# A change to a kernel

A Trainium2 kernel in raw Bass. Each change is traced through the code before it is run; then its result is given, and at the end why.

## The inputs

From the reference program:

~~~python
D_MODEL = 1024
BATCH = 1
SEQ = 512
DEPTH = 2
D_MIX = D_MODEL
D_CONV = D_MIX // 4
D_LRU = D_MIX // 4
D_ATTN = D_MIX // 2
CONV_KERNEL = 31
LRU_HEADS = 4
LRU_HEAD_DIM = D_LRU // LRU_HEADS
LRU_CONV = 4
LRU_C = 8.0
HEAD_DIM = 64
N_Q_HEADS = D_ATTN // HEAD_DIM
N_KV_HEADS = 2
GQA_REP = N_Q_HEADS // N_KV_HEADS
KV_DIM = N_KV_HEADS * HEAD_DIM
WINDOW = 128
BLOCK = 128
REL_BUCKETS = 32
REL_MAX_DIST = 128
D_FF = 2816
ALPHA = (2.0 * DEPTH) ** 0.25
BETA = (8.0 * DEPTH) ** -0.25
LN_EPS = 1e-5
D_IN = 2 * D_CONV + 2 * D_LRU + D_ATTN + 2 * KV_DIM
DEPTH_2 = 1
CTX_LEN = 256
GRID_W = 64
CHUNK = 128
ROWS_PER_CHUNK = CHUNK // GRID_W
EPS = 1e-6
SSD_HEAD_DIM = 64
SSD_HEADS = D_MODEL // SSD_HEAD_DIM
SSD_WIDTH = SSD_HEADS * SSD_HEAD_DIM
SSD_GROUPS = 4
SSD_STATE = 128
SSD_CONV = 3
DT_MIN = 0.001
DT_MAX = 0.1
GN = SSD_GROUPS * SSD_STATE
N_XBC = SSD_WIDTH + 2 * GN
N_SCAN = N_XBC + 2 * SSD_HEADS
MLP_WIDTH = D_MODEL
MLP_GROUP_DIM = 128
N_EXPERTS = 16
def setup_inputs(seed=0):
    out = dict(first_inputs(seed))
    for name, value in second_inputs(seed + 1).items():
        if name != "x":
            out[name + "_2"] = value
    return out
def setup_inputs(seed=0):
    import zlib
    import numpy as np
    out = dict(_drawn_inputs(seed))
    spreads = {}
    factors = {'lru_bx': 8.0, 'attn_sinks': 6.59, 'c_ctx_2': 2.76, 'd_skip_2': 8.0}
    for name, (base, spread) in spreads.items():
        noise = np.random.default_rng([zlib.crc32(name.encode()), seed]).standard_normal(out[name].shape)
        drawn = base * np.exp(spread * noise) if base else spread * noise
        out[name] = __import__('jax').numpy.asarray(drawn.astype(out[name].dtype))
    for name, factor in factors.items():
        out[name] = (out[name] * factor).astype(out[name].dtype)
    return out
~~~

## The kernel

This version passes the check below. Parts that the changes do not touch are left out, as marked.

~~~python
import concourse.bass as bass
from concourse import mybir
from contextlib import ExitStack
import numpy as np
def first_block_program(nc, d, mem):
    f32 = mybir.dt.float32
    ALU, ACT, AX = mybir.AluOpType, mybir.ActivationFunctionType, mybir.AxisListType
    ALPHA = (2.0 * 2) ** 0.25
    L, KT, FT, T = 2, 8, 22, 512
    HEADS, WIN = 8, 128
    SLOTS, HT, HK = 4, T // 2, FT // 2
    ctx = ExitStack()
    with ctx:
        arena, psum, scratch = mem["arena"], mem["psum"], mem["scratch"]
        cursor = [0]
        def place(*shape):
            size = int(np.prod(shape))
            v = arena[:, cursor[0]:cursor[0] + size]
            cursor[0] += size
            assert cursor[0] <= mem["size"], cursor[0]
            if len(shape) == 2:
                return v.rearrange("p (a b) -> p a b", b=shape[1])
            if len(shape) == 3:
                return v.rearrange("p (a b c) -> p a b c", b=shape[1], c=shape[2])
            return v
# ... lines 26 to 28 left out
        ident = place(128)
# ... lines 30 to 33 left out
        ring = [place(2048) for _ in range(SLOTS)]
        wsum_at = cursor[0]
        wsum = [place(3 * 512) for _ in range(2)]
# ... lines 37 to 57 left out
        mx, nmx, esink, esum, rsum = (place(2, HEADS) for _ in range(5))
        hid_at = cursor[0]
        hid = place(7, HK, HT)
        blocks = [place(5, HT) for _ in range(2)]
# ... lines 62 to 68 left out
        r_gate, i_gate, decay, mult = (place(2, T) for _ in range(4))
# ... lines 70 to 73 left out
        prob = [place(HEADS, 2 * WIN) for _ in range(2)]
# ... lines 75 to 180 left out
        MIX = [("a", 0), ("g", 0), ("a", 1), ("g", 1), ("xb", 0), ("xb", 1), ("k", 0), ("q", 0),
# ... lines 182 to 187 left out
        def _(sp):
# ... lines 189 to 286 left out
        def _(pool):
# ... lines 288 to 295 left out
            pool.memset(ident, 0.0)
# ... lines 297 to 300 left out
            pool.affine_select(out=ident, in_=ident, compare_op=ALU.not_equal, fill=1.0, base=0,
# ... lines 302 to 327 left out
            def sum_tiles(l, n):
                for i in range(3):
# ... lines 330 to 336 left out
                    else:
                        for k in (2 * i, 2 * i + 1):
                            pool.drain()
                            last = pool.tensor_tensor(acc, acc, rT[:, k, :], ALU.add)
                last.then_inc(acc_ready, 1)
# ... lines 342 to 359 left out
        def _(pe):
# ... lines 361 to 363 left out
            for j, k in enumerate(NORM_ORDER):
                if j >= 2:
                    pe.wait_ge(x_ready, j - 1)
                for t in range(4):
                    mm = pe.transpose(bank(6 + j % 2)[:, t * 128:(t + 1) * 128],
                                      x_tok[:, t, k * 128:(k + 1) * 128], ident)
                mm.then_inc(x_tr, 1)
            def parameters():
                pe.wait_ge(rows_in, 16 * 11)
                pe.wait_ge(more_rows, 16 * (11 * (L - 1) + 9))
                for l in range(L):
                    pe.transpose(psum[:, 4, l * 132:l * 132 + 70], rows[0:70, 2 * l, :], ident[0:70, 0:70])
                    mm = pe.transpose(psum[:, 4, l * 132 + 70:l * 132 + 132], rows[0:62, 2 * l + 1, :],
                                      ident[0:62, 0:62])
                pe.transpose(psum[:, 4, 264:376], rows[0:112, 4, :], ident[0:112, 0:112])
                mm = pe.transpose(psum[:, 4, 376:424], rows[0:48, 5, :], ident[0:48, 0:48])
# ... lines 380 to 383 left out
            def keep_clock(b, n):
                for _ in range(n):
                    pe.matmul(bank(b), onesD, row_of.rearrange("p g c -> p (g c)"), start=True, stop=True)
# ... lines 387 to 389 left out
            def norm_stats(n):
# ... lines 391 to 400 left out
                keep_clock(at + 3, 2 if n % 3 == 1 else 4)
# ... lines 402 to 410 left out
                keep_clock(2 if n % 3 == 1 else 4 - at, 1)
# ... lines 412 to 416 left out
                keep_clock(2 if n % 3 == 1 else 4 - at, 9 if n == 5 else (1, 3, 3)[n % 3])
# ... lines 418 to 429 left out
            def ada_columns():
                pe.wait_ge(ada_rows_in, 64 * 24)
                for h in range(2):
                    for g in range(4):
                        mm = pe.matmul(psum[:, set_at(3, 0) + 1, 48 * h:48 * h + 48],
                                       ada_rows[0:48, g, h * 128:h * 128 + 128], ident[0:48, 0:48],
# ... lines 436 to 438 left out
            def products(b0, wv, sv, k, right, first, last, sums_of=None, only=None):
                left = ((0, 0, wv[:, 0, k, 0, :], B11), (0, HT, wv[:, 1, k, 0, :], B21),
# ... lines 441 to 443 left out
                for i, (b, c, w, x) in enumerate(left):
# ... lines 445 to 448 left out
                    mm = pe.matmul(psum[:, b0 + b, c:c + HT], w, right(x), start=(first and c == 0),
                                   stop=last, skip_group_check=True)
                return mm
            def fine_product(b0, w, extra, x, fine, first):
                w = w.rearrange("p f (d k c) -> p f d k c", d=2, c=128)
                extra = extra.rearrange("p s (k c) -> p s k c", c=128)
                for n in range(7):
                    for k in range(2):
                        left, right = ((w[:, 0, 1, k, :], x(2 + k, 0)), (extra[:, 1, k, :], fine[:, 2, k, :]),
# ... lines 458 to 460 left out
                        mm = pe.matmul(psum[:, b0 + n // 4, n % 4 * 128:n % 4 * 128 + 128], left, right,
# ... lines 462 to 470 left out
            def fine_unit(f, i):
                at, j, m = ffn_at(f), f * 10 + i - 1, (i + 1) % 2
                b0 = set_at(f, m)
                raw, _ = raw_of(at, i)
# ... lines 475 to 568 left out
            def turn(l, n, r0):
                if r0 == 0:
                    pe.wait_ge(prob_ready, l * 4 + n + 1)
                for r in (r0, r0 + 1):
# ... lines 573 to 578 left out
                    for h in (2 * r, 2 * r + 1):
                        for half in ((0, 1) if n else (1,)):
                            c = ((h % 2) * 2 + half) * 128
                            mm = pe.transpose(psum[:, 2 + r % 2, c:c + 128],
                                              prob[n][:, h, half * 128:half * 128 + 128], ident)
# ... lines 584 to 598 left out
            def mixer(l):
                def unit(n, j0=0, j1=KT):
                    kind, _ = MIX[n]
# ... lines 602 to 695 left out
        def _(act):
# ... lines 697 to 717 left out
            for j, k in enumerate(NORM_ORDER):
                act.wait_ge(x_tr, j + 1)
                act.copy(xT[:, k, :], bank(6 + j % 2)).then_inc(x_ready, 1)
# ... lines 721 to 744 left out
            def ffn(f):
                at = ffn_at(f)
                def first_product(to, g, b0):
                    act.wait_ge(unit_done, g + 1)
                    act.copy(to, psum[:, b0, 0:HT]).then_inc(first_ready, 1)
                def snapshot(to, b0):
                    act.copy(snaps[:, to, :], psum[:, b0:b0 + 2, :].rearrange("p b c -> p (b c)")[:, 0:896])\
                       .then_inc(snap_done, 1)
                def silu(i):
# ... lines 754 to 757 left out
                    gate, _ = gate_up(i)
# ... lines 759 to 762 left out
                for i in range(1, UP):
                    j, b0 = f * 10 + i - 1, set_at(f, (i + 1) % 2)
                    gate, up = gate_up(i)
                    if i == 1:
                        act.wait_ge(prod_done, 4 * j + 1)
                        act.copy(p5_of(i), bank(b0 + 3)).then_inc(snap_done, 1)
                        act.wait_ge(prod_done, 4 * j + 2)
                        snapshot(gate, b0)
                    else:
# ... lines 772 to 774 left out
                        act.copy(p5_of(i), bank(b0 + 3)).then_inc(snap_done, 1)
# ... lines 776 to 791 left out
                for q in range(4):
                    if q == 3:
                        early_squares(n)
                    else:
                        for j in (2 * q, 2 * q + 1):
# ... lines 797 to 800 left out
                            act.copy(ada_part, psum[:, b, 0:256]).then_inc(ada_out, 1)
                    first_product(blocks[q % 2][:, 4, :], at + 2 * UP + 4 * q + 3, set_at(f, q % 2))
                norm(n, f % 2 * 16)
            def exps(l, n):
                act.wait_ge(max_ready, l * 4 + n + 1)
                first = 0 if n else WIN
                for h in range(HEADS):
                    p = prob[n][:, h, first:]
                    act.activation(p, p, ACT.Exp, bias=nmx[:, n % 2, h:h + 1],
                                   accum_out=esum[:, n % 2, h:h + 1])
                act.activation(esink[:, n % 2, :], esink[:, n % 2, :], ACT.Exp).then_inc(exp_ready, 1)
            def copies(l, n):
                for r in range(4):
# ... lines 814 to 816 left out
                    act.copy(probT[:, 2 * r:2 * r + 2, first:, :], src[:, :, first:, :])\
                       .then_inc(pt_ready, 1)
            def output(l, n):
                act.wait_ge(o_done, l * 4 + n + 1)
                act.copy(yT[:, 4:8, n * 128:(n + 1) * 128],
                         psum[:, 1, :].rearrange("p (j q) -> p j q", q=128)).then_inc(o_used, 1)
            def mixer(l):
# ... lines 824 to 844 left out
                for t in range(2):
                    last = act.activation(i_gate[:, t, :], bank(6 + t), ACT.Sigmoid, bias=col(BX + t))
                last.then_inc(gates_ready, 1)
                put(9)
                act.drain()
                for t in range(2):
                    act.activation(decay[:, t, :], r_gate[:, t, :], ACT.Exp, scale=col(C8 + t))
                    last = act.activation(mult[:, t, :], r_gate[:, t, :], ACT.Tanh, scale=col(NC8 + t))
                last.then_inc(decay_ready, 1)
# ... lines 854 to 889 left out
        def _(dve):
# ... lines 891 to 1010 left out
            def coarse_first(at, i):
                raw, _ = raw_of(at, i)
# ... lines 1013 to 1016 left out
            def coarse_second(at, i):
                raw, _ = raw_of(at, i)
                dve.tensor_tensor(s2, s1, raw[:, 0, 0], ALU.subtract)
            def coarse_third(at, i):
                raw, _ = raw_of(at, i)
                dve.tensor_tensor(s4_of(i), raw[:, 0, 1], s2, ALU.subtract)
            def fine_sums(at, i, which):
                _, base = raw_of(at, i)
# ... lines 1025 to 1162 left out
            def taps(out, pad, n, w, bias, first=0, end=None):
                for c in range(first, n if end is None else end):
                    for t in range(2):
                        src = pad[:, t, c:c + T]
                        if c == 0:
                            last = dve.tensor_scalar(out[:, t, :], src, col(w + t), col(bias + t),
                                                     ALU.mult, ALU.add)
                        else:
                            last = dve.scalar_tensor_tensor(out=out[:, t, :], in0=src,
# ... lines 1172 to 1175 left out
                return last
# ... lines 1177 to 1283 left out
def second_mixer_program(nc, d, mem):
    f32 = mybir.dt.float32
    ALU, ACT, AX = mybir.AluOpType, mybir.ActivationFunctionType, mybir.AxisListType
    KT, T, C = 8, 512, 256
    NT, NC, CH = 4, 2, 128
# ... lines 1289 to 1292 left out
    with ctx:
        arena, psum = mem["arena"], mem["psum"]
        cursor = [0]
        def place(*shape):
            size = int(np.prod(shape))
            v = arena[:, cursor[0]:cursor[0] + size]
            cursor[0] += size
            assert cursor[0] <= mem["size"], cursor[0]
            if len(shape) == 2:
                return v.rearrange("p (a b) -> p a b", b=shape[1])
            if len(shape) == 3:
                return v.rearrange("p (a b c) -> p a b c", b=shape[1], c=shape[2])
            return v
# ... lines 1306 to 1308 left out
        ident = place(128)
        mod = place(49, 2)[:, 1:, :]
        params = place(160)
        ring = [place(2048) for _ in range(2)]
# ... lines 1313 to 1320 left out
        dt, dta, dt_y, dt_z, dt_q, dt_s = (place(6, 32) for _ in range(6))
# ... lines 1322 to 1341 left out
        state = [place(NT, 1024) for _ in range(2)]
        scan_at = cursor[0]
        df, db, cf, cb = (place(2, 4, CH) for _ in range(4))
        before = arena[:, scan_at:scan_at + 4096]
# ... lines 1346 to 1368 left out
        HT = T // 2
# ... lines 1370 to 1413 left out
        def _(sp):
# ... lines 1415 to 1489 left out
        def _(pool):
# ... lines 1491 to 1532 left out
        def _(pe):
# ... lines 1534 to 1549 left out
            def keep_clock(b, n):
                for _ in range(n):
                    pe.matmul(bank(b), onesD, res[:, 0, :], start=True, stop=True)
# ... lines 1553 to 1580 left out
            def to_tokens(x, n, round0, x_count):
                pe.wait_ge(s["xbc_ready"], x_count)
                for r in range(3 * n):
# ... lines 1584 to 1586 left out
                    for q in range(4):
                        mm = pe.transpose(psum[:, 6 + r % 2, q * 128:(q + 1) * 128],
                                          x[:, 4 * part + q, c * CH:(c + 1) * CH], ident)
# ... lines 1590 to 1600 left out
            def states(k0, some, unit0=None):
                for k, (way, t, _, _) in enumerate(some, k0):
# ... lines 1603 to 1617 left out
            keep_clock(3, 1)
# ... lines 1619 to 1623 left out
            for j, b in enumerate((2, 3, 6, 7)):
                for k in (2 * j, 2 * j + 1):
                    for t in range(NC):
                        at = (k % 2) * C + t * 128
                        mm = pe.transpose(psum[:, b, at:at + 128], c_tok[:, t, k * 128:(k + 1) * 128], ident)
# ... lines 1629 to 1718 left out
            for r in range(2):
                for q in range(4):
                    mm = pe.transpose(psum[:, 2 + r, q * 128:(q + 1) * 128], ws_in[:, 4 * r + q, :], ident)
# ... lines 1722 to 1790 left out
            keep_clock(0, 5)
        @block.scalar
        def _(act):
# ... lines 1794 to 1798 left out
            def unit_copies(pair, pad, width):
                for side in range(2):
                    act.wait_ge(unit_done, pair * 2 + side + 3)
                    act.copy(pad[:, side, 1:1 + width], psum[:, side, 0:width]).then_inc(bank_free[side], 1)
# ... lines 1803 to 1819 left out
            def token_copies(n, round0):
                for r in range(3 * n):
# ... lines 1822 to 1824 left out
                    act.copy(to, bank(6 + r % 2)).then_inc(s["tr_used"], 1)
# ... lines 1826 to 1831 left out
            for j, b in enumerate((2, 3, 6, 7)):
                act.wait_ge(s["ctx_tr"], j + 1)
                act.copy(c_flat[:, j * 512:(j + 1) * 512], bank(b))
# ... lines 1835 to 1863 left out
            def decay_matrices(n):
# ... lines 1865 to 1871 left out
                for way, m, ready in ((1, db, "fb_ready"), (0, df, "ff_ready")):
                    for h in range(4):
                        at = H * way + 4 * g + h
                        last = act.activation(m[:, b, h, :], m[:, b, h, :], ACT.Exp,
                                              bias=nacum[:, c, at:at + 1])
                    last.then_inc(s[ready], 1)
# ... lines 1878 to 1886 left out
            for n in range(NT * G):
# ... lines 1888 to 1900 left out
                if n >= 14:
                    act.wait_ge(s["v_mean"], 1)
                    for t in (2 * n - 28, 2 * n - 27):
                        act.activation(sq_v, v_tok[:, t, :], ACT.Square, accum_out=v_var[:, t:t + 1])
# ... lines 1905 to 1911 left out
            for r in range(2):
                last = act.copy(ws_T[:, 4 * r:4 * r + 4, :].rearrange("p a b -> p (a b)"), bank(2 + r))
            last.then_inc(s["ws_ok"], 1)
# ... lines 1915 to 1933 left out
            for u in range(20):
                act.wait_ge(unit_done, JOINT + u + 3)
                act.copy(blocks[u % 4][:, 4, :], psum[:, 4 * (u % 2), 0:HT]).then_inc(s["first_ok"], 1)
# ... lines 1937 to 1941 left out
        def _(dve):
# ... lines 1943 to 1961 left out
            dve.tensor_reduce(same_head, ident.rearrange("p (g h) -> p h g", h=32), AX.X, ALU.add)
            dve.sem_inc(s["zero_ok"], 1)
            def scan_units(pair0, n, pad, width, tile0=0):
                for i in range(n):
                    for side in range(2):
# ... lines 1967 to 1970 left out
                        for c in (1, 2):
                            dve.drain()
                            last = dve.scalar_tensor_tensor(out=o, in0=pad[:, side, c:c + width], scalar=w[c],
                                                            in1=o, op0=ALU.mult, op1=ALU.add)
                        last.then_inc(s["conv_done"], 1)
# ... lines 1976 to 2023 left out
            def weigh(k):
                way, t, _, _ = all_steps[k]
# ... lines 2026 to 2083 left out
            def masked(n):
# ... lines 2085 to 2088 left out
                for m, at, mask in ((df, 2 + 3 * b, mask_f), (db, 3 + 3 * b, mask_b)):
                    last = dve.tensor_tensor(m[:, b, :, :], psum[:, at, :].rearrange("p (h i) -> p h i", i=CH),
                                             mask.unsqueeze(1).to_broadcast([128, 4, CH]), ALU.add)
                last.then_inc(s["tm_ready"], 1)
# ... lines 2093 to 2104 left out
            def skip(n):
# ... lines 2106 to 2108 left out
                for t in range(2):
                    k = 2 * g + t
                    last = dve.scalar_tensor_tensor(out=y[:, k, chunk], in0=xbc[:, k, chunk],
# ... lines 2112 to 2114 left out
                last.then_inc(s["y_used"], 1)
# ... lines 2116 to 2119 left out
            for n in range(NT * G):
# ... lines 2121 to 2131 left out
                if n in (12, 13):
                    for t in (2 * n - 24, 2 * n - 23):
                        last = dve.tensor_scalar(v_tok[:, t, :], v_tok[:, t, :], v_sum[:, t:t + 1], None, ALU.subtract)
                    if n == 13:
                        last.then_inc(s["v_mean"], 1)
# ... lines 2137 to 2261 left out
def experts_program(nc, d, mem):
    f32 = mybir.dt.float32
    ALU, ACT, AX = mybir.AluOpType, mybir.ActivationFunctionType, mybir.AxisListType
    KT, T, NT, E, CAP, D = 8, 512, 4, 16, 64, 1024
    PAIRS, SLOTS, UNITS = E // 2, 18, 24
    ctx = ExitStack()
    with ctx:
        arena, psum = mem["arena"], mem["psum"]
        xf_dram = nc.dram_tensor("gathered_from", (T, D), f32, kind="Internal").ap()
        slots_from = mem["slots_from"]
        cursor, limit = [0], [slots_from]
        def place(*shape):
            size = int(np.prod(shape))
            v = arena[:, cursor[0]:cursor[0] + size]
            cursor[0] += size
            assert cursor[0] <= limit[0], cursor[0]
            if len(shape) == 2:
                return v.rearrange("p (a b) -> p a b", b=shape[1])
            if len(shape) == 3:
                return v.rearrange("p (a b c) -> p a b c", b=shape[1], c=shape[2])
            return v
        res = place(KT, T)
        ident = place(128)
        mod = place(49, 2)[:, 1:, :]
        params = place(160)
        onesD, eps6 = place(128), place(1)
        nscale = place(KT)
        root = place(128)
        rstd_tok = place(NT)
        same_expert = place(32)
# ... lines 2292 to 2297 stand in the diff
        by_row = place(2, KT)
        token = place(1)
        y = place(D)
        gate_row = place(D)
        rows_at = place(2, T)
        pair_rows = place(PAIRS, 128)[0:E]
        xg_hid = place(3 * D)
        scatters = place(3, T)
        token_iota = place(T)
        cursor[0], limit[0] = slots_from + 32768, mem["size"]
        res_tok = place(NT, D)
        xg_tok = place(D)
        index = ctx.enter_context(nc.sbuf_tensor("expert_tokens", [128, 1], mybir.dt.uint32))
        def two_rows(at):
            return arena[:, at:at + 2 * D].rearrange("p (r c) -> p r c", r=2)
        def interleaved(x, k):
            return x[:, 256 * (k // 2) + k % 2:256 * (k // 2) + 256:2]
        late = (slots_from + 8192, slots_from + 16384, 0)
        ring = mem["expert_slots"] + [two_rows(at + 2 * D * i) for at in late for i in range(2)]
        squares = arena[:, late[0]:late[0] + KT * T].rearrange("p (a b) -> p a b", b=T)
        xf_tok = arena[:, late[1]:late[1] + NT * D].rearrange("p (a b) -> p a b", b=D)
        out_tok = arena[:, slots_from:slots_from + NT * D].rearrange("p (a b) -> p a b", b=D)
        final_w = ring[2][:, 0, :]
# ... lines 2321 to 2326 stand in the diff
        aff_rows, slot_rows = rows_at[0:E, 0, :], rows_at[0:E, 1, :]
# ... lines 2328 to 2334 stand in the diff
        def landed(n):
            return 16 * (n // SLOTS + 1)
        def used(n):
            return SLOTS + n + 1
        block = ctx.enter_context(nc.Block())
        @block.sync
        def _(sp):
            sp.dma_start(w_router, d["router_w_2"][0].rearrange("(k p) e -> p k e", p=128))\
              .then_inc(s["router_in"], 16)
            sp.dma_start(slot_of_part, d["slot_of_partition"]).then_inc(s["const_in"], 16)
            sp.dma_start(pair_rows, d["pair_selector"]).then_inc(s["const_in"], 16)
            def load(n):
                q, u = n // UNITS, n % UNITS
                name, j, e = ("w_gate_2", "w_up_2", "w_down_2")[u // KT], u % KT // 2, u % 2
                src = d[name][0, 2 * q + e, j * 256:(j + 1) * 256, :]
                sp.dma_start(ring[n % SLOTS], src.rearrange("(p r) c -> p r c", r=2)).then_inc(w_ready[n % SLOTS], 16)
            sp.wait_ge(s["var_done"], 1)
            load(12)
            load(13)
            sp.wait_ge(s["tok_ok"], 2 * NT)
            load(16)
            load(17)
            for t in range(NT):
                sp.wait_ge(s["xf_ok"], t + 1)
                sp.dma_start(xf_dram[t * 128:(t + 1) * 128, :], xf_tok[:, t, :]).then_inc(s["xf_out"], 16)
            sp.wait_ge(s["xf_out"], 16 * NT)
            load(14)
            load(15)
            for n in range(SLOTS, UNITS * PAIRS):
                sp.wait_ge(s["unit_used"], used(n - SLOTS))
                load(n)
            last = UNITS * PAIRS - SLOTS + (2 - UNITS * PAIRS) % SLOTS
            sp.wait_ge(s["unit_used"], used(last))
            sp.dma_start(final_w, d["final_norm_w_2"].partition_broadcast(128)).then_inc(s["final_in"], 16)
            for t in range(NT):
                sp.wait_ge(s["out_ok"], t + 1)
                sp.dma_start(d["out"][0, t * 128:(t + 1) * 128, :], out_tok[:, t, :]).then_inc(s["out_done"], 16)
            sp.wait_ge(s["out_done"], 16 * NT)
        @block.gpsimd
        def _(pool):
            pool.memset(onesD, 1.0 / 1024)
            pool.memset(w_scaled, 0.0)
            pool.memset(ones_row, 1.0)
            pool.memset(eps6, 1e-6)
# ... lines 2379 to 2388 stand in the diff
        @block.tensor
        def _(pe):
            pe.sem_inc(s["unit_used"], SLOTS)
            def to_rows(rounds):
                for r in rounds:
                    if r >= 2:
                        pe.wait_ge(s["tok_ok"], r - 1)
                    for k in range(4):
                        out = psum[:, 6 + r % 2, k * 128:(k + 1) * 128]
                        if r < 2 * NT:
                            mm = pe.transpose(out, res[:, 4 * (r % 2) + k, (r // 2) * 128:(r // 2 + 1) * 128], ident)
                        else:
                            col = mod[:, 40 + 4 * (r % 2) + k, 0:1]
                            mm = pe.matmul(out, col.to_broadcast([128, 128]), ident, start=True, stop=True)
                    mm.then_inc(s["tok_tr"], 1)
            to_rows(range(2))
            pe.wait_ge(s["consts"], 1)
            for k in range(KT):
                pe.wait_ge(s["sq_dve" if k % 2 else "sq_act"], k // 2 + 1)
                for g in range(4):
                    mm = pe.matmul(psum[32 * g:32 * g + 32, 5, 0:128], onesD[:, 0:32],
                                   squares[:, k, g * 128:g * 128 + 128], start=(k == 0), stop=(k == KT - 1))
            mm.then_inc(s["var_done"], 1)
            pe.wait_ge(s["ws_ready"], 1)
            for j in range(2):
                for g in range(4):
# ... lines 2415 to 2417 left out
            for k in range(KT):
                mm = pe.matmul(psum[:, 3, 0:E], mod[:, 24 + k, 0:1].to_broadcast([128, 128]), w_router[:, k, :],
                               start=(k == 0), stop=(k == KT - 1))
            mm.then_inc(s["shift_done"], 1)
            pe.wait_ge(s["root_ok"], 1)
            pe.transpose(psum[:, 1, 0:128], root, ident).then_inc(s["root_tr"], 1)
            pe.wait_ge(s["part_ok"], 1)
            for t in range(NT):
                mm = pe.matmul(psum[:, 4, t * E:(t + 1) * E], logit_part[:, t * 128:(t + 1) * 128],
                               same_expert[:, 0:E], start=True, stop=True)
            mm.then_inc(s["logit_done"], 1)
            to_rows(range(2, 4))
            pe.wait_ge(s["aff_ok"], 1)
            for t in range(NT):
                mm = pe.transpose(psum[0:E, 0, t * 128:(t + 1) * 128], aff[:, t, :], ident)
            mm.then_inc(s["affT_done"], 1)
            to_rows(range(4, 2 * NT + 2))
            for r in range(2):
                for h in range(2):
                    for w, x in enumerate((nscale, mod[:, 24:32, 0])):
                        mm = pe.matmul(psum[64 * h:64 * h + 64, 5, 8 * w + r:8 * w + 8:2], ident[:, r::2], x[:, h::2],
                                       start=True, stop=True, skip_group_check=True)
            mm.then_inc(s["perm_done"], 1)
            def keep_clock(n):
                for _ in range(n):
                    pe.matmul(psum[:, 3, :], onesD, ident.unsqueeze(1).to_broadcast([128, 4, 128]), start=True,
# ... lines 2444 to 2455 stand in the diff
                    if k % 4 == 3:
                        mm.then_inc(s["xg_tr"], 1)
            def both_experts(bank0, x, n, j):
                for e in range(2):
                    pe.wait_ge(w_ready[(n + e) % SLOTS], landed(n + e))
                for r in range(2):
                    k = 2 * j + r
                    for half in range(2):
                        for e in range(2):
                            mm = pe.matmul(psum[64 * e:64 * e + 64, bank0 + half, :], x[:, k, 64 * e:64 * e + 64],
                                           ring[(n + e) % SLOTS][:, r, half * 512:(half + 1) * 512],
                                           start=(k == 0), stop=(k == KT - 1))
                mm.then_inc(s["unit_used"], 2)
            def put_back(q, m, bank):
                if m < 2:
                    pe.wait_ge(s["y_free"], 2 * q + m + 1)
                t, half = m // 2, m % 2
                pe.matmul(psum[:, bank, :], scatters[:, q % 3, t * 128:(t + 1) * 128],
                          y[:, half * 512:(half + 1) * 512], start=True, stop=True)\
                  .then_inc(s["sc_done"], 1)
            def put_back_after(q, m):
                if m >= 2:
                    pe.wait_ge(s["res_ok"], 8 * q + m - 1)
                elif q:
                    pe.wait_ge(s["res_ok"], 8 * q)
# ... lines 2481 to 2491 stand in the diff
                if q:
                    for m in (4, 5):
                        put_back_after(q - 1, m)
                if q + 1 < PAIRS:
                    pe.wait_ge(s["scat_ok"], q + 2)
                for k in range(KT):
                    if k % 4 == 0:
                        pe.wait_ge(s["hid_ok"], 2 * q + k // 4 + 1)
                    mm = pe.transpose(psum[:, k // 4, (k % 4) * 128:(k % 4 + 1) * 128],
                                      interleaved(hid, k), ident)
                    if k % 4 == 3:
                        mm.then_inc(s["hT_done"], 1)
                if q:
                    for m in (6, 7):
                        put_back_after(q - 1, m)
                for j in range(KT // 2):
                    if j == 0:
                        pe.wait_ge(s["hT_act"], q + 1)
                    if j == 2:
                        pe.wait_ge(s["hT_dve"], q + 1)
                    both_experts(6, hidT, UNITS * q + 2 * KT + 2 * j, j)
# ... lines 2513 to 2522 stand in the diff
                if m >= 4:
                    pe.wait_ge(s["res_ok"], 8 * (PAIRS - 1) + m - 3)
                put_back(PAIRS - 1, m, m % 4)
        @block.scalar
        def _(act):
            for k in range(0, KT, 2):
                act.activation(squares[:, k, :], res[:, k, :], ACT.Square).then_inc(s["sq_act"], 1)
            act.wait_ge(s["consts"], 1)
            act.activation(root[:, 0:1], eps6, ACT.Sqrt)
            act.drain()
            act.wait_ge(s["var_done"], 1)
            act.activation(root, psum[:, 5, 0:128], ACT.Sqrt, bias=eps6).then_inc(s["std_ready"], 1)
            act.wait_ge(s["part_done"], 1)
            act.copy(logit_part, psum[:, 2, :]).then_inc(s["part_ok"], 1)
            def rows_out(rounds):
                for r in rounds:
                    act.wait_ge(s["tok_tr"], r + 1)
                    to = res_tok[:, r // 2, :] if r < 2 * NT else gate_row
                    act.copy(to[:, (r % 2) * 512:(r % 2 + 1) * 512], psum[:, 6 + r % 2, :]).then_inc(s["tok_ok"], 1)
            rows_out(range(2))
            act.wait_ge(s["aff_sub"], 1)
            act.activation(aff, aff, ACT.Exp).then_inc(s["aff_exp"], 1)
            rows_out(range(2, 2 * NT))
            act.wait_ge(s["rstd_ok"], 1)
            act.drain()
            for t in range(NT):
                act.activation(xf_tok[:, t, :], res_tok[:, t, :], ACT.Copy, scale=rstd_tok[:, t:t + 1])\
                   .then_inc(s["xf_ok"], 1)
# ... lines 2551 to 2556 stand in the diff
                for k in range(4):
                    last = act.activation(xg[:, k, :], psum[:, 2, k * 128:(k + 1) * 128], ACT.Identity,
                                          bias=by_row[:, 1, k:k + 1], scale=by_row[:, 0, k:k + 1])
                last.then_inc(s["xg_act"], 1)
            gathered(0)
            for q in range(PAIRS):
                act.wait_ge(s["unit_used"], used(UNITS * q + KT - 1))
                act.activation(hid, psum[:, 0:2, :].rearrange("p b c -> p (b c)"), ACT.Silu)\
                   .then_inc(s["silu_ok"], 1)
                act.wait_ge(s["hT_done"], 2 * q + 1)
                act.copy(hidT[:, 0:4, :].rearrange("p k c -> p (k c)"), psum[:, 0, :]).then_inc(s["hT_act"], 1)
                if q + 1 < PAIRS:
                    gathered(q + 1)
            act.wait_ge(s["f_one"], 1)
            act.activation(f_sq, f_rstd, ACT.Sqrt)
            act.drain()
            for t in range(NT):
                act.wait_ge(s["res_ok"], KT * (PAIRS - 1) + 2 * t + 2)
                act.activation(xf_tok[:, t, :], res_tok[:, t, :], ACT.Square, accum_out=f_sq[:, t:t + 1])
                act.drain()
                act.activation(f_rstd[:, t:t + 1], f_sq[:, t:t + 1], ACT.Sqrt, scale=1.0 / D, bias=eps6)\
                   .then_inc(s["fstd"], 1)
        @block.vector
        def _(dve):
            scale2 = mod[:, 32:40, 0:1].rearrange("p k w -> p (k w)")
            dve.scalar_tensor_tensor(out=nscale, in0=scale2, scalar=1.0, in1=params[:, 72:80],
# ... lines 2583 to 2589 left out
            dve.tensor_tensor(w_scaled[:, :, 0:E], w_router, nscale.unsqueeze(2).to_broadcast([128, KT, E]), ALU.mult)\
               .then_inc(s["ws_ready"], 1)
            dve.tensor_reduce(same_expert, ident.rearrange("p (g h) -> p h g", h=32), AX.X, ALU.add)
            dve.memset(xg_tok[:, 0:T], 1.0)
            dve.wait_ge(s["std_ready"], 1)
            dve.reciprocal(root, root)
            dve.drain()
            dve.sem_inc(s["root_ok"], 1)
            dve.wait_ge(s["root_tr"], 1)
            dve.tensor_copy(rstd_tok, psum[:, 1, 0:128].rearrange("p (g c) -> p g c", c=32)[:, :, 0])
            dve.drain()
            dve.sem_inc(s["rstd_ok"], 1)
            dve.wait_ge(s["logit_done"], 1)
            logits = psum[:, 4, 0:NT * E].rearrange("p (t e) -> p t e", e=E)
            dve.tensor_tensor(aff, logits, rstd_tok.unsqueeze(2).to_broadcast([128, NT, E]), ALU.mult)
            dve.wait_ge(s["shift_done"], 1)
            dve.drain()
            dve.tensor_tensor(aff, aff, psum[:, 3, 0:E].unsqueeze(1).to_broadcast([128, NT, E]), ALU.add)
            dve.drain()
            dve.tensor_reduce(amax, aff, AX.X, ALU.max)
            dve.drain()
            dve.tensor_tensor(aff, aff, amax.unsqueeze(2).to_broadcast([128, NT, E]), ALU.subtract)\
               .then_inc(s["aff_sub"], 1)
            dve.wait_ge(s["aff_exp"], 1)
            dve.tensor_reduce(asum, aff, AX.X, ALU.add)
            dve.drain()
            dve.reciprocal(asum, asum)
            dve.drain()
            dve.tensor_tensor(aff, aff, asum.unsqueeze(2).to_broadcast([128, NT, E]), ALU.mult)\
               .then_inc(s["aff_ok"], 1)
            dve.tensor_tensor_scan(token_iota, xg_tok[:, 0:T], xg_tok[:, 0:T], 0.0, ALU.mult, ALU.add)
# ... lines 2621 to 2633 stand in the diff
            dve.wait_ge(s["consts"], 1)
            dve.tensor_tensor_scan(pos, ones_row, taken, 0.0, ALU.mult, ALU.add)
# ... lines 2636 to 2651 stand in the diff
                dve.wait_ge(s["xg_tr"], 2 * q + 2)
                for k in range(4, KT):
                    last = dve.tensor_scalar(xg[:, k, :], psum[:, 3, (k - 4) * 128:(k - 3) * 128],
                                             by_row[:, 0, k:k + 1], by_row[:, 1, k:k + 1], ALU.mult, ALU.add)
                last.then_inc(s["xg_dve"], 1)
            def add_back(q, m, bank):
                dve.wait_ge(s["sc_done"], q * 8 + (m + 1))
                part = res_tok[:, m // 2, (m % 2) * 512:(m % 2 + 1) * 512]
                dve.tensor_tensor(part, part, psum[:, bank, :], ALU.add).then_inc(s["res_ok"], 1)
            def weigh(q):
                dve.wait_ge(s["unit_used"], used(UNITS * q + UNITS - 1))
                for h in range(2):
                    part = slice(512 * h, 512 * h + 512)
                    dve.tensor_tensor(y[:, part], psum[:, 6 + h, :], gate_row[:, part], ALU.mult)\
                       .then_inc(s["y_free"], 1)
            def pair(q):
                if q == 0:
                    dve.wait_ge(s["tok_ok"], 2 * NT + 2)
                else:
                    weigh(q - 1)
                    for m in range(4):
                        add_back(q - 1, m, 4 + m % 2)
                if q + 1 < PAIRS:
                    tokens_of(q + 1)
                dve.wait_ge(s["silu_ok"], q + 1)
                dve.wait_ge(s["unit_used"], used(UNITS * q + 2 * KT - 1))
                for h in range(2):
                    part = hid[:, h * 512:h * 512 + 512]
                    dve.tensor_tensor(part, part, psum[:, 2 + h, :], ALU.mult).then_inc(s["hid_ok"], 1)
                if q:
                    for m in (4, 5):
                        add_back(q - 1, m, 4 + m % 2)
                dve.wait_ge(s["hT_done"], 2 * q + 2)
                dve.tensor_copy(hidT[:, 4:8, :].rearrange("p k c -> p (k c)"), psum[:, 1, :]).then_inc(s["hT_dve"], 1)
                if q:
                    for m in (6, 7):
                        add_back(q - 1, m, 4 + m % 2)
                if q + 1 < PAIRS:
                    gathered(q + 1)
            def finish(t):
                dve.wait_ge(s["fstd"], t + 1)
                dve.reciprocal(f_rstd[:, t:t + 1], f_rstd[:, t:t + 1])
                dve.drain()
# ... lines 2695 to 2702 stand in the diff
            dve.wait_ge(s["final_in"], 16)
            for t in range(NT):
                for m in (2 * t, 2 * t + 1):
                    add_back(PAIRS - 1, m, m % 4)
                if t:
                    finish(t - 1)
            finish(NT - 1)
    nc.clear_and_free_semaphores(mem["expert_in"])
_INS = ("x rel_bias ln_g ln_b ffn_w_gate ffn_w_up ffn_w_down w_in conv_dw_w conv_dw_b conv_ln_g conv_ln_b "
        "lru_conv_w lru_conv_b lru_wa lru_ba lru_wx lru_bx lru_lambda attn_sinks w_out c_2 ctx_2 c_ctx_2 "
        "ada_w_2 ada_b_2 norm1_w_2 norm2_w_2 w_in_2 conv_w_2 conv_b_2 dt_bias_2 a_log_2 d_skip_2 "
        "ssd_norm_w_2 sgu_ln_w_2 sgu_ln_b_2 w_s_2 b_s_2 w_pa_2 w_pb_2 w_o_2 router_w_2 w_gate_2 w_up_2 "
        "w_down_2 final_norm_w_2").split()
def shape_constants():
    dist = 127 - np.arange(128)
    far = 16 + (np.log(np.maximum(dist, 1) / 16) / np.log(8) * 16).astype(int)
    bucket = np.where(dist < 16, dist, np.minimum(far, 31))
    onehot = (np.arange(32)[:, None] == bucket[None, :]).astype(np.float32)
    part = np.arange(128)
    selector = (np.arange(16)[:, None, None] == 2 * np.arange(8)[None, :, None] + part // 64)
    return {"bucket_onehot": onehot, "slot_iota": np.arange(64, dtype=np.float32),
            "slot_of_partition": (part % 64).astype(np.float32)[:, None],
            "pair_selector": selector.astype(np.float32)}
def build(nc, d):
    f32 = mybir.dt.float32
    size = 53000
    scratch = nc.dram_tensor("band_scratch", (8, 128, 384), f32, kind="Internal").ap()
    d["res_scratch"] = nc.dram_tensor("residual_scratch", (128, 8, 512), f32, kind="Internal").ap()
    with ExitStack() as ctx:
        mem = {"arena": ctx.enter_context(nc.sbuf_tensor("arena", [128, size], f32)),
               "psum": ctx.enter_context(nc.psum_tensor("psum", [128, 8, 512], f32)),
# ... lines 2734 to 2757 left out
~~~

## The check

Each version is built for the chip and then run in the instruction-level simulator with its race detector on. The run must end, and the outputs must be finite and agree with the reference within bounds. A version can fail by a data race, a semaphore race, a deadlock, NaN or inf, wrong values, a read of memory that it has not written, or a refusal by the build. The simulator fills memory that was never written with NaN and refuses most reads of bytes that still belong to an earlier tile.

## Change 1, to the kernel above

~~~diff
--- before.py
+++ after.py
@@ -2292,6 +2292,7 @@
         w_router = place(KT, E)
         w_scaled = place(KT, 32)
         f_sq, f_rstd = place(NT), place(NT)
+        slot_tok = place(NT, 2)
         aff = place(NT, E)
         amax, asum = place(NT), place(NT)
         slot_of_part, slot_plus = place(1), place(1)
@@ -2321,6 +2322,7 @@
         xg, hidT = (xg_hid[:, i * D:(i + 1) * D].rearrange("p (a b) -> p a b", b=128) for i in (0, 2))
         hid = xg_hid[:, D:2 * D]
         logit_part = y[:, 0:T]
+        picks = y[:, T:2 * T].rearrange("p (t e c) -> p t e c", t=NT, e=2)
         wide = xg_hid[0:E, :]
         aff_row, left, taken, pos, ones_row = (wide[:, i * T:(i + 1) * T] for i in range(5))
         top8 = wide[:, 5 * T:5 * T + 8]
@@ -2328,7 +2330,7 @@
         s = {n: mem["sem"]("e_" + n) for n in (
             "consts const_in ws_ready sq_act sq_dve router_in part_done part_ok shift_done var_done std_ready root_ok "
             "root_tr rstd_ok logit_done aff_sub aff_exp xf_ok xf_out "
-            "aff_ok affT_done slot_ok tok_tr tok_ok final_in "
+            "aff_ok affT_done aff_copied slot_ok slot_tr picks_ok tok_tr tok_ok final_in "
             "perm_done perm_ok unit_used rows_done gates_done scat_ok token_ok gather_in xg_tr xg_act xg_dve silu_ok hid_ok hT_done hT_act hT_dve "
             "y_free sc_done res_ok fstd f_one out_ok out_done").split()}
         w_ready = mem["expert_in"] + [mem["sem"](f"e_w_ready{i}") for i in range(len(mem["expert_in"]), SLOTS)]
@@ -2379,10 +2381,9 @@
             pool.drain()
             pool.sem_inc(s["consts"], 1)
             pool.wait_ge(s["xf_out"], 16 * NT)
-            for q in range(PAIRS):
-                pool.wait_ge(s["token_ok"], q + 1)
-                if q:
-                    pool.wait_ge(s["xg_tr"], 2 * q)
+            for q in range(1, PAIRS):
+                pool.wait_ge(s["token_ok"], q)
+                pool.wait_ge(s["xg_tr"], 2 * q)
                 pool.indirect_dma_start(xg_tok, None, xf_dram,
                                         bass.IndirectOffsetOnAxis(ap=index[:, 0:1], axis=0))\
                     .then_inc(s["gather_in"], 16)
@@ -2444,12 +2445,22 @@
                               stop=True)
             keep_clock(12)
             def rows_of(q):
-                pe.matmul(psum[:, 0, :], pair_rows[:, q, :], slot_rows, start=True, stop=True)\
+                b = 0 if q else 4
+                pe.matmul(psum[:, b, :], pair_rows[:, q, :], slot_rows, start=True, stop=True)\
                   .then_inc(s["rows_done"], 1)
-                pe.matmul(psum[:, 1, :], pair_rows[:, q, :], aff_rows, start=True, stop=True)\
+                pe.matmul(psum[:, b + 1, :], pair_rows[:, q, :], aff_rows, start=True, stop=True)\
                   .then_inc(s["gates_done"], 1)
+            def picked():
+                pe.wait_ge(s["picks_ok"], 1)
+                for k in range(KT):
+                    for t in range(NT):
+                        mm = pe.matmul(psum[:, 2 + k // 4, (k % 4) * 128:(k % 4 + 1) * 128],
+                                       interleaved(res_tok[:, t, :], k), picks[:, t, :, :].rearrange("p e c -> p (e c)"),
+                                       start=(t == 0), stop=(t == NT - 1))
+                    if k % 4 == 3:
+                        mm.then_inc(s["xg_tr"], 1)
             def gathered(q):
-                pe.wait_ge(s["gather_in"], 16 * q + 16)
+                pe.wait_ge(s["gather_in"], 16 * q)
                 for k in range(KT):
                     mm = pe.transpose(psum[:, 2 + k // 4, (k % 4) * 128:(k % 4 + 1) * 128],
                                       interleaved(xg_tok, k), ident)
@@ -2481,11 +2492,15 @@
                 put_back(q, m, 4 + m % 2)
             def pair(q):
                 pe.wait_ge(s["xg_act"], q + 1)
-                pe.wait_ge(s["xg_dve"], q + 1)
                 for u in range(0, 2 * KT, 2):
+                    if u == 4:
+                        pe.wait_ge(s["xg_dve"], q + 1)
                     both_experts(2 * (u // KT), xg, UNITS * q + u, u % KT // 2)
                     if q and u in (2, 4, 6, 8):
                         put_back_after(q - 1, (u - 2) // 2)
+                    if q == 0 and u == 2:
+                        pe.wait_ge(s["const_in"], 32)
+                        rows_of(0)
                     if u == 10 and q + 1 < PAIRS:
                         pe.wait_ge(s["silu_ok"], q + 1)
                         rows_of(q + 1)
@@ -2513,10 +2528,13 @@
                     if j == 2 and q + 1 < PAIRS:
                         gathered(q + 1)
             pe.wait_ge(s["slot_ok"], 1)
-            pe.wait_ge(s["const_in"], 32)
-            rows_of(0)
-            keep_clock(6)
-            gathered(0)
+            pe.wait_ge(s["tok_ok"], 2 * NT + 2)
+            for t in range(NT):
+                mm = pe.transpose(psum[:, 6, t * E:(t + 1) * E], slot_rows[:, t * 128:(t + 1) * 128], ident[0:E, 0:E])
+            mm.then_inc(s["slot_tr"], 1)
+            keep_clock(2)
+            picked()
+            pe.wait_ge(s["aff_copied"], 1)
             for q in range(PAIRS):
                 pair(q)
             for m in range(2 * NT):
@@ -2551,6 +2569,8 @@
             rows_out(range(2 * NT, 2 * NT + 2))
             act.wait_ge(s["perm_done"], 1)
             act.copy(by_row.rearrange("p w k -> p (w k)"), psum[:, 5, 0:2 * KT]).then_inc(s["perm_ok"], 1)
+            act.wait_ge(s["slot_ok"], 1)
+            act.copy(aff_rows, psum[0:E, 0, :]).then_inc(s["aff_copied"], 1)
             act.drain()
             def gathered(q):
                 act.wait_ge(s["xg_tr"], 2 * q + 1)
@@ -2621,13 +2641,12 @@
             dve.wait_ge(s["const_in"], 32)
             dve.tensor_scalar(slot_plus, slot_of_part, 1.0, None, ALU.add)
             dve.wait_ge(s["affT_done"], 1)
-            dve.tensor_copy(left, psum[0:E, 0, :])
-            dve.tensor_copy(aff_rows, psum[0:E, 0, :])
-            for _ in range(CAP // 8):
-                dve.drain()
-                dve.max(top8, left)
-                dve.drain()
-                dve.match_replace(left, top8, left, -1.0)
+            for i in range(CAP // 8):
+                rest = left if i else psum[0:E, 0, :]
+                dve.drain()
+                dve.max(top8, rest)
+                dve.drain()
+                dve.match_replace(left, top8, rest, -1.0)
             dve.drain()
             dve.tensor_scalar(taken, left, 0.0, None, ALU.is_lt)
             dve.drain()
@@ -2636,16 +2655,26 @@
             dve.drain()
             dve.tensor_tensor(slot_rows, pos, taken, ALU.mult).then_inc(s["slot_ok"], 1)
             def tokens_of(q):
-                sc = scatters[:, q % 3, :]
+                sc, b = scatters[:, q % 3, :], 0 if q else 4
                 dve.wait_ge(s["rows_done"], q + 1)
-                dve.scalar_tensor_tensor(out=xg_tok[:, 0:T], in0=psum[:, 0, :], scalar=slot_plus, in1=token_iota,
-                                         op0=ALU.is_equal, op1=ALU.mult, accum_out=token)
-                dve.drain()
-                dve.tensor_scalar(index[:, 0:1], token, -1.0, None, ALU.add).then_inc(s["token_ok"], 1)
-                dve.tensor_scalar(sc, psum[:, 0, :], slot_plus, None, ALU.is_equal)
+                if q:
+                    dve.scalar_tensor_tensor(out=xg_tok[:, 0:T], in0=psum[:, b, :], scalar=slot_plus, in1=token_iota,
+                                             op0=ALU.is_equal, op1=ALU.mult, accum_out=token)
+                    dve.drain()
+                    dve.tensor_scalar(index[:, 0:1], token, -1.0, None, ALU.add).then_inc(s["token_ok"], 1)
+                dve.tensor_scalar(sc, psum[:, b, :], slot_plus, None, ALU.is_equal)
                 dve.wait_ge(s["gates_done"], q + 1)
                 dve.drain()
-                dve.tensor_tensor(sc, sc, psum[:, 1, :], ALU.mult).then_inc(s["scat_ok"], 1)
+                dve.tensor_tensor(sc, sc, psum[:, b + 1, :], ALU.mult).then_inc(s["scat_ok"], 1)
+            def pick():
+                dve.wait_ge(s["slot_tr"], 1)
+                dve.tensor_copy(slot_tok, psum[:, 6, 0:NT * E].rearrange("p (t e) -> p t e", e=E)[:, :, 0:2])
+                dve.drain()
+                for t in range(NT):
+                    for e in range(2):
+                        last = dve.tensor_scalar(picks[:, t, e, :], token_iota[:, 0:CAP], slot_tok[:, t, e:e + 1],
+                                                 rstd_tok[:, t:t + 1], ALU.is_equal, ALU.mult)
+                last.then_inc(s["picks_ok"], 1)
             def gathered(q):
                 if q == 0:
                     dve.wait_ge(s["perm_ok"], 1)
@@ -2695,8 +2724,9 @@
                 dve.scalar_tensor_tensor(out=out_tok[:, t, :], in0=res_tok[:, t, :], scalar=f_rstd[:, t:t + 1],
                                          in1=final_w, op0=ALU.mult, op1=ALU.mult).then_inc(s["out_ok"], 1)
             dve.memset(f_rstd, 1.0).then_inc(s["f_one"], 1)
+            pick()
+            gathered(0)
             tokens_of(0)
-            gathered(0)
             for q in range(PAIRS):
                 pair(q)
             weigh(PAIRS - 1)
~~~

### Trace

1. Hunks in order.
   - `slot_tok = place(NT, 2)`: 8 more fp32 per partition.
   - `picks`: the view `y[:, 512:1024]` as (4, 2, 64).
   - Semaphores `aff_copied`, `slot_tr`, `picks_ok` are added.
   - Pool gathers for q = 1..7 only, waiting `token_ok >= q` and `xg_tr >= 2q`.
   - PE `rows_of(0)` goes to banks 4 and 5. `picked()` writes banks 2 and 3. `gathered` waits `16 * q`.
   - PE `pair`: the `xg_dve` wait moves to u == 4, and `rows_of(0)` follows u == 2.
   - PE prologue: four transposes of `slot_rows` into bank 6, `keep_clock(2)`, `picked()`, a wait on `aff_copied`.
   - ACT copies `aff_rows` from bank 0 after `slot_ok`.
   - DVE top-8 loop: its first trip reads bank 0 directly.
   - DVE `tokens_of` skips the index for q = 0. `pick()` is new, and the order becomes pick, gathered(0), tokens_of(0).

2. Space and aliases. The growth is 32 bytes. `logit_part` is `y[:, 0:512]` and `picks` is the other half, so they are disjoint. `y` is next written by `weigh(0)`, which waits for `used(23)`, an increment PE makes long after `picked()`. That closes the WAR.

3. Top-8 loop. At i = 0, `rest` is `psum[0:E, 0, :]`; `max` reads it, then `match_replace(left, top8, rest, -1.0)` writes all 512 columns of `left`. Trips 1..7 read `left` after a drain. Is a PSUM input legal? The Trainium skill's PSUM page lets VectorE read PSUM and limits one instruction to one PSUM tensor input; `top8` is in SBUF. Does PE write bank 0 meanwhile? After `affT_done` it writes banks 6/7, 5 and 3, then waits `slot_ok`. The longer read of bank 0 is safe.

4. `aff_rows`. The writer is now ACT, after `slot_ok`, when DVE has finished with bank 0. PE then writes banks 6, 3 and 2, and waits `aff_copied >= 1` before `pair(0)` touches bank 0. The first reader, `rows_of(0)`, follows that wait. ACT reaches the copy after `perm_done`, which PE signals before waiting `slot_ok`, and `picked()` does not need `aff_copied`. No cycle forms.

5. Bank 6. Earlier `to_rows` rounds are read by ACT; `tok_ok >= 10` covers all ten rounds, so bank 6 is free. The transposes take [16, 128] with `ident[0:16, 0:16]` and give [128, 16] at columns 0, 16, 32, 48. DVE waits `slot_tr` and copies experts 0 and 1 to `slot_tok` [128, 4, 2]. The next PE write of bank 6 comes after `picks_ok`. `keep_clock(2)` uses bank 3, whose shift logits DVE consumed before `aff_ok`, which PE already awaited.

6. Values of `picks`. `token_iota` is a running count 1..512, so its first 64 columns hold c + 1. `slot_rows` holds 1..64 for taken tokens and 0 otherwise. At t = 0, e = 0, column c is rstd exactly where this token has slot c + 1; t = 3, e = 1 is the same form. `slot_of_partition` and `pair_selector` put e = part // 64 and slot = part % 64, matching the merged column 64e + c. Both pointer scalars are fp32 [128, 1]; `slot_tok` is drained before use, and `rstd_tok` has been drained since `rstd_ok`.

7. `picked()` by hand. k = 0: columns 0, 2, ..., 254 of `res_tok`, four t matmuls accumulate into bank 2 columns 0..127. k = 3 ends bank 2 and raises `xg_tr` to 1; k = 4 opens bank 3 and k = 7 raises it to 2. Does each later `start` in a bank damage an earlier group? It clears bits, not data, and the earlier group is complete, so the sums remain. The output is [feature, slot] with rstd included, equal to the old transpose of gathered `xf_tok = res_tok * rstd`. All `res_tok` pieces are covered by `tok_ok`; its next change is `add_back(0, ...)`, after PE has moved on to `sc_done`.

8. Consumers of `xg`. ACT waits `xg_tr >= 1` and fills k = 0..3; DVE waits 2 and fills k = 4..7. PE u = 0 uses k = 0, 1 and u = 2 uses k = 2, 3 under `xg_act`; u = 4 uses k = 4, 5 under `xg_dve`. Banks 2 and 3 are rewritten at u = 8, after both waits. `wide` overlaps `xg`, `hid` and `hidT`, but its last reads precede `slot_ok`, hence every `xg_tr` increment. Banks 0 and 1 for q >= 1 were released by `hT_act` and `hT_dve` in the previous pair.

9. `rows_of(0)` in banks 4 and 5. Bank 4 held logits, consumed before `aff_ok`. Bank 5 held the permutation, read by ACT before the `aff_copied` increment on its FIFO. DVE `tokens_of(0)` reads 4 and 5. Can `put_back(0, 0)` or `put_back(0, 1)` overwrite them early? They wait `y_free` 1 and 2, incremented by `weigh(0)` after those reads. `pair_rows` is covered by `const_in >= 32`, both DMAs.

10. Deadlock around the reorder. DVE does `gathered(0)`, giving `xg_dve = 1`, then waits `rows_done >= 1`; PE gives that after u = 2, before its own wait at u = 4. Then `tokens_of(1)` waits `rows_done >= 2`, given at u = 10 after silu. `scat_ok` goes 1, 2; PE waits 2 before transposing into banks 0 and 1. In pair 1, `put_back` at u = 2 needs `weigh(0)`, which follows DVE `gathered(1)`, fed by PE in pair 0. The order is consistent.

11. Gather counts. `tokens_of(1)` makes `token_ok` 1; Pool q = 1 waits 1 and `xg_tr >= 2` (from `picked()`), then `gather_in` is 16; PE `gathered(1)` waits 16 and lifts `xg_tr` to 4. Middle, q = 4: `token_ok` 4, `xg_tr` 8, `gather_in` 64. Last, q = 7: 7, 14, 112. Could `tokens_of(2)` overwrite `index` or `xg_tok` under a gather? DVE `gathered(1)` has waited `xg_tr >= 4`, after PE saw the first gather land. The q = 0 skip also leaves no unwritten index in use.

12. Weighing. Nothing found fails. The riskiest access is `rows_of(0)` in banks 4 and 5 beside `put_back(0, ...)`, closed by `y_free` in DVE order; next is the PSUM source of `match_replace`, legal as a single PSUM input. Semaphore capacity is set in omitted lines. The forecast is a pass.

Verdict before the run: it passes the check (chance of passing: 88 in 100).

### Result

The version passed the check. It also gave the right result on a Trainium2 chip.

## Why change 1 passed

A near version failed with a data race:

~~~text
PsumBankConflict: PSUM bank conflict (core 0): Activation READ(psum) and the earlier DVE READ(psum) both use PSUM bank 0, partitions 0-31, and nothing orders them: the earlier instruction is DVE instruction #2287 and engine Activation is only synchronized with DVE instructions through #2283.
Prior Instruction I-18033 : DVE MatchReplace out=[dt.float32@arena_set+9882:[[53000, 16], [1, 512]]] in=[dt.float32@arena_set+11930:[[53000, 16], [1, 8]], dt.float32@psum_set:[[4096, 16], [1, 512]]] imm_value=-1.0 
[cut]
~~~

From that version to this one:

~~~diff
--- before.py
+++ after.py
@@ -2529,4 +2529,5 @@
                         gathered(q + 1)
             pe.wait_ge(s["slot_ok"], 1)
+            pe.wait_ge(s["tok_ok"], 2 * NT + 2)
             for t in range(NT):
                 mm = pe.transpose(psum[:, 6, t * E:(t + 1) * E], slot_rows[:, t * 128:(t + 1) * 128], ident[0:E, 0:E])
@@ -2569,5 +2570,5 @@
             act.wait_ge(s["perm_done"], 1)
             act.copy(by_row.rearrange("p w k -> p (w k)"), psum[:, 5, 0:2 * KT]).then_inc(s["perm_ok"], 1)
-            act.wait_ge(s["affT_done"], 1)
+            act.wait_ge(s["slot_ok"], 1)
             act.copy(aff_rows, psum[0:E, 0, :]).then_inc(s["aff_copied"], 1)
             act.drain()
~~~

The place most easily broken is PSUM bank 0, rows `0:E`. DVE now reads it in place in the first top-8 trip, through `rest = left if i else psum[0:E, 0, :]`. The copy into `aff_rows` has moved to ACT, which reads the same bank and partitions. The Trainium skill's PSUM page says two different engines on one bank and 32-partition quadrant collide even when both only read, so the absence of a write protects nothing.

The near version let ACT start on `act.wait_ge(s["affT_done"], 1)`. That is the increment which also releases DVE, so neither engine was ordered behind the other. The message names this pair: an Activation read of bank 0, partitions 0-31, against DVE instruction #2287, a `MatchReplace` whose input is `psum_set`.

This version has `act.wait_ge(s["slot_ok"], 1)`. DVE increments `slot_ok` on the `slot_rows` product, after all eight trips, and only the first trip reads bank 0. In the kernel before the change both readers of the transposed affinities in bank 0 were on DVE: `tensor_copy(left, ...)` and `tensor_copy(aff_rows, ...)`.

PE does not write bank 0 again until `pair(0)`, behind `pe.wait_ge(s["aff_copied"], 1)`. The added `tok_ok` wait covers another hazard, in bank 6, that of ACT's last row copy out of it; the printed message does not show it.

The trace in hindsight. The forecast was right. Step 4 decided it: ACT copies "after `slot_ok`, when DVE has finished with bank 0". Step 3 asked only about PE as a rival for bank 0, and step 4 supplied the ACT side. Step 5 gave the right reason for `tok_ok >= 10`: ten rounds, the last two through banks 6 and 7. Step 12 ranked banks 4 and 5 as the riskiest access, while the near failure lay in bank 0; its orderings for banks 4 and 5 do hold. Its remark on semaphore capacity rested on left-out lines, and the passing build settles that doubt, as well as the PSUM source of `match_replace`. The chip run gave the right result too.

To carry over. When a PSUM read moves to another engine, or an engine starts reading PSUM in place, check that the two readers of that bank and quadrant are ordered with each other. Both waiting for the same producer is not enough.
